# A change to a kernel

A Trainium2 kernel in raw Bass. Each change is traced through the code before it is run; then its result is given, and at the end why.

## The inputs

From the reference program:

~~~python
D_MODEL = 1024
BATCH = 1
SEQ = 256
DEPTH = 2
PLE_DIM = 256
N_NORMS = 6
EPS = 1e-6
D_RNN = 1024
N_RNN_BLOCKS = 16
RNN_BLOCK = D_RNN // N_RNN_BLOCKS
CONV_WIDTH = 4
LRU_C = 8.0
N_DIFF_HEADS = 8
DIFF_HEAD_DIM = 64
DIFF_V_DIM = 2 * DIFF_HEAD_DIM
D_QK = N_DIFF_HEADS * 2 * DIFF_HEAD_DIM
D_ATTN = N_DIFF_HEADS * DIFF_V_DIM
ROPE_THETA = 10000.0
Q_BLOCK = 128
D_FF = 3584
N_EXPERTS = 8
TOP_K = 2
N_DENSE_LAYERS = (DEPTH + 1) // 2
N_MOE_LAYERS = DEPTH // 2
D_IN = 2 * D_RNN + 2 * D_QK + D_ATTN + 2 * D_MODEL
SPLIT_POINTS = (D_RNN, 2 * D_RNN, 2 * D_RNN + D_QK, 2 * D_RNN + 2 * D_QK,
                2 * D_RNN + 2 * D_QK + D_ATTN, 2 * D_RNN + 2 * D_QK + D_ATTN + D_MODEL)
kernel_name = 'hybrid_rglru_diffattn_moe_block'
~~~

The reference program's inputs, by name, type and shape:

~~~text
x: float32 [1, 256, 1024]
p: float32 [2, 1, 256, 256]
positions: int32 [1, 256]
norm_g: float32 [2, 6, 1024]
w_in: float32 [2, 1024, 7168]
conv_w: float32 [2, 4, 1024]
conv_b: float32 [2, 1024]
lru_wa: float32 [2, 16, 64, 64]
lru_ba: float32 [2, 1024]
lru_wx: float32 [2, 16, 64, 64]
lru_bx: float32 [2, 1024]
lru_lam: float32 [2, 1024]
diff_lambda: float32 [2, 4, 64]
subln_g: float32 [2, 128]
w_proj_a: float32 [2, 1024, 1024]
w_proj_b: float32 [2, 1024, 1024]
w_out: float32 [2, 1024, 1024]
ffn_w_gate: float32 [1, 1024, 3584]
ffn_w_up: float32 [1, 1024, 3584]
ffn_w_down: float32 [1, 3584, 1024]
router_w: float32 [1, 1024, 8]
moe_w_gate: float32 [1, 8, 1024, 3584]
moe_w_up: float32 [1, 8, 1024, 3584]
moe_w_down: float32 [1, 8, 3584, 1024]
ple_w_proj: float32 [2, 256, 1024]
ple_w_gate: float32 [2, 1024, 1024]
~~~

## The kernel

This version passes the check below. Parts that the changes do not touch are left out, as marked.

~~~python
import math
from contextlib import ExitStack
import numpy as np
import concourse.bass as bass
from concourse import mybir
ALU = mybir.AluOpType
ACT = mybir.ActivationFunctionType
AX = mybir.AxisListType
F32 = mybir.dt.float32
F32R = mybir.dt.float32r
I32 = mybir.dt.int32
P = 128
D = 1024
# ... lines 14 to 16 left out
BLK = SEQ // P
# ... lines 18 to 20 left out
EPS = 1e-6
# ... lines 22 to 30 left out
CH = 2048
RAW = 6
HC = CH // 2
SPL = 3
MIX = 40
GU = 28
FFN = 42
PP0 = MIX
FFN0 = PP0 + 1
GATE0 = FFN0 + FFN
BASE = (0, GATE0 + 4)
PLEP1 = BASE[1] + MIX
MOE0 = PLEP1 + 1
# ... lines 44 to 54 left out
MOVING, HELD = 192, 0
assert FFN % RAW == 0 and FFN % SPL == 0
def bass_hybrid_rglru_diffattn_moe(nc, x, p, positions, norm_g, w_in, conv_w, conv_b, lru_wa, lru_ba, lru_wx,
# ... lines 58 to 61 left out
    with ctx:
        base0 = 16512
        cursor = [base0]
        def at(name, off, shape, dt=F32):
            return nc.alloc_sbuf_tensor_at(name, shape, dt, offset=off)
# ... lines 67 to 71 left out
        raw = [keep(f"raw{i}", [P, CH]) for i in range(RAW)]
        first = cursor[0]
        whi = [keep(f"whi{i}", [P, CH], F32R) for i in range(SPL)]
        wlo = [keep(f"wlo{i}", [P, CH], F32R) for i in range(SPL)]
# ... lines 76 to 105 left out
        def beside(off, phase):
            return off + (first + phase - off) % LANE
        arena = beside(cursor[0], MOVING)
        KB = 1024
        end = 229344
        a0 = arena
        HHL = at("HHL", a0, [P, 2, KT, SEQ], F32R)
        HH, HL = HHL[:, 0], HHL[:, 1]
# ... lines 114 to 120 left out
        o_rt = o_bd + 8 * KB
        T2 = at("T2", o_rt, [P, KT, SEQ])
        IG = at("IG", o_rt + 8 * KB, [P, KT, SEQ])
# ... lines 124 to 129 stand in the diff
        SQ = at("SQ", o_gel, [P, KT, SEQ])
        o_q = o_gel + 8 * KB
        Q = at("Q", o_q, [P, KT, SEQ])
        K = at("K", o_q + 8 * KB, [P, KT, SEQ])
        SGB = at("SGB", o_q + 8 * KB, [P, BLK, D])
        V = at("V", o_q + 16 * KB, [P, BLK, D])
        o_sga = o_q + 24 * KB
        SGA = at("SGA", o_sga, [P, BLK, D])
# ... lines 138 to 152 left out
        PP = (at("PP0", o_sga, [P, BLK, D]), at("PP1", o_q + 16 * KB, [P, BLK, D]))
        PHI = at("PHI", o_rt + 12 * KB, [P, PKT, SEQ], F32R)
        PLO = at("PLO", o_rt + 14 * KB, [P, PKT, SEQ], F32R)
        GROW = (at("GROW0", o_q, [P, D]), at("GROW1", a1 + 56 * KB, [P, D]), at("GROW2", o_q + 8 * KB, [P, D]),
                at("GROW3", o_q, [P, D]), at("GROW4", a0 + 12 * KB, [P, D]), at("GROW5", o_q + 8 * KB, [P, D]))
# ... lines 158 to 164 stand in the diff
        HTOK = at("HTOK", o_gel, [P, BLK, D])
        CMP = at("CMP", o_bd, [P, 2, BLK, EXPERTS, EXPERTS])
# ... lines 167 to 172 left out
        FACC = at("FACC", o_q, [P, BLK, D])
# ... lines 174 to 193 left out
        PLACE = at("PLACE", o_l + 512, [P, 5, BLK, EXPERTS])
# ... lines 195 to 203 left out
        def ssz(b, h):
            return STAT[:, 2 * b + h:2 * b + h + 1]
        def ssx(b, h):
            return STAT[:, 4 + 2 * b + h:5 + 2 * b + h]
        def stat(i, b):
            return STAT[:, 8 + 2 * i + b:9 + 2 * i + b]
        BZ, DZ, RZ, BX, DX, RC = range(6)
# ... lines 211 to 215 left out
        B = [ctx.enter_context(nc.psum_tensor(f"bank{i}", [P, 512], F32)) for i in range(8)]
        def sem(name):
            return ctx.enter_context(nc.semaphore(name))
        s_w = [sem(f"s_w{i}") for i in range(RAW)]
        s_hi = sem("s_hi")
        s_lo = sem("s_lo")
        s_pe = sem("s_pe")
# ... lines 223 to 232 left out
        s_dc = sem("s_dc")
# ... lines 234 to 236 left out
        s_g = sem("s_g")
# ... lines 238 to 282 left out
        s_z = sem("s_z")
        s_zq = sem("s_zq")
        s_zd = sem("s_zd")
        s_zh = sem("s_zh")
        s_zb = sem("s_zb")
        s_zs = sem("s_zs")
        s_zp = sem("s_zp")
        s_gz = sem("s_gz")
# ... lines 291 to 364 left out
        def straight(bank):
            return bank[:, :].rearrange("p (n a) -> p a n", a=2)
        def by_halves(row):
            return row.rearrange("p (a n) -> p a n", a=2)
# ... lines 369 to 377 stand in the diff
            return {2: 0, 4: 5, 5: 9}[n] + order(n, b, h)
        def part(q):
            return slice(512 + 256 * q, 768 + 256 * q)
        def hcount(m, b, h):
            return 4 * (m if m < 4 else m - 1) + 2 * b + h + 1
# ... lines 383 to 389 stand in the diff
        def rt1(n):
            return RT[:, n, :, 0:1]
        over, count, zero = RT[:, CNT, 0, :], RT[:, CNT, 1, :], RT[:, TMP, 0, :]
        Z_BANK = ((4, 5), (6, 7))
# ... lines 394 to 396 left out
        PP_BANK = ((0, 4), (1, 5))
        PP_LAST = (5, 0)
        T_BANK = (((4, 6), (5, 7)), ((2, 3), (2, 3)), ((2, 3), (2, 3)), ((6, 7), (2, 3)), ((2, 3), (2, 3)),
# ... lines 400 to 402 left out
        def _(sp):
            def load(b, jobs, src, k):
                if isinstance(jobs, int) and b + FFN * jobs < RAW:
                    pass
                else:
                    sp.wait_ge(s_lo, 2 * (b - RAW + 1) + 2 * FFN * jobs)
                sp.dma_start(raw[b % RAW][:, :].rearrange("p (k n) -> p k n", k=k), src).then_inc(s_w[b % RAW], 16)
# ... lines 410 to 453 left out
            gate, up = rows(ffn_w_gate[0]), rows(ffn_w_up[0])
# ... lines 455 to 485 left out
        def _(pool):
# ... lines 487 to 529 left out
            def power_z(n, b):
                pool.wait_ge(s_zb, 2 * n + b + 1)
                nc.gpsimd.tensor_tensor(stat(RZ, b), stat(BZ, b), MHALF[:, :], ALU.pow).then_inc(s_zs, 1)
            def power_x(m, b):
                pool.wait_ge(s_xb, 2 * m + b + 1)
                nc.gpsimd.tensor_tensor(stat(RC, b), stat(BX, b), MHALF[:, :], ALU.pow).then_inc(s_rc, 1)
            def gain_row(dst, layer, n, s):
                pool.dma_start(dst[:, :], norm_g[layer, n:n + 1].partition_broadcast(P)[:, 0, :]).then_inc(s, 16)
# ... lines 538 to 540 left out
            for b in range(BLK):
                power_z(0, b)
            for b in range(BLK):
                power_x(1, b)
            pool.wait_ge(f_l, FT // 2)
# ... lines 546 to 551 stand in the diff
            pool.wait_ge(s_bdz, 3)
            zeros = BD[:, 0, :, :].rearrange("p k n -> p (k n)")
            pool.dma_start(lists.rearrange("(j s) w -> s j w", s=TOKENS),
                           zeros[:, 0:2 * MAX_JOBS + 2].rearrange("p (j w) -> p j w", w=2)).then_inc(m_lz, 16)
# ... lines 556 to 568 stand in the diff
            pool.wait_ge(m_yd, 32)
            gates(1)
            exchange(1)
            pool.wait_ge(s_yb, 4)
            gain_row(GROW[3], 1, 1, s_g)
# ... lines 574 to 580 left out
            done = [0]
            g = nc.gpsimd
            def link(ins):
                done[0] += 1
                ins.then_inc(s_pc, 1)
                pool.wait_ge(s_pc, done[0])
# ... lines 587 to 606 left out
            def places():
                over_row, row = PLACE[:, 0], PLACE[:, 1]
# ... lines 609 to 622 left out
                late, rest_ = PLACE[:, 0, :, 0:2], PLACE[:, 0, :, 2:4]
# ... lines 624 to 687 left out
            for b in range(BLK):
                for h in range(2):
                    f = FACC[:, b, half(h)]
# ... lines 691 to 696 stand in the diff
            def link(ins):
                chain[0] += 1
                ins.then_inc(s_ac, 1)
                act.wait_ge(s_ac, chain[0])
            for s, n in ((m_s, 2), (m_y, 2)):
                act.sem_inc(s, n)
            def load(dst, src, s):
                act.dma_start(dst, src).then_inc(s, 16)
# ... lines 705 to 713 left out
            def hi(b, jobs=0, parts=range(2)):
                act.wait_ge(s_w[b % RAW], 16 * (b // RAW + 1) + 16 * (FFN // RAW) * jobs)
                for e in parts:
                    if not (isinstance(jobs, int) and b + FFN * jobs < SPL):
# ... lines 718 to 723 stand in the diff
            squared = []
            def square(src, sums, s):
                if squared:
                    act.wait_ge(*squared[-1])
                nc.scalar.activation(SQJ[:, 0:src.shape[-1]], src, ACT.Square, accum_out=sums).then_inc(s, 1)
                squared.append((s, sum(1 for done, _ in squared if done is s) + 1))
            def square_z(n, b, h):
                if n in (0, 3):
                    if b == 0:
                        act.wait_ge(s_z, (1 if n == 0 else 8) + h)
                    else:
                        act.wait_ge(s_pe, 2 * (BASE[n // 3] + 36 + 2 * h + 2))
                    square(B[Z_BANK[b][h]][:, :], ssz(b, h), s_zq)
                elif n == 1:
                    if (b, h) == (1, 1):
                        act.wait_ge(s_pe, 2 * (FFN0 + FFN))
                    else:
                        act.wait_ge(s_z, 3 + 2 * b + h)
                    square(B[Z_BANK[b][h]][:, :], ssz(b, h), s_zq)
                else:
                    act.wait_ge(s_zp, pcount(n, b, h))
                    src = FACC if n == 4 else Z[n // 3]
                    square(src[:, b, part(0) if n != 4 and (b, h) == (1, 1) else half(h)], ssz(b, h), s_zq)
            def root_z(n, b):
                act.wait_ge(s_zb, 2 * n + b + 1)
                halved = n in (2, 5) and b == 1
                if halved:
                    act.wait_ge(s_zd, n // 3 + 1)
                else:
                    act.wait_ge(s_zq, zcount(n, b, 1))
                nc.scalar.activation(stat(DZ, b), LAST[:, 0:1] if halved else ssz(b, 1), ACT.Sqrt, bias=stat(BZ, b),
                                     scale=1.0 / D).then_inc(s_zs, 1)
            def square_x(m, b):
                for h in range(2):
                    if m:
                        act.wait_ge(s_xn, xcount(m - 1, b, h))
                    else:
                        act.wait_ge(s_ldx[b], 16)
                    square(X[:, b, half(h)], ssx(b, h), s_xq)
            def root_x(m, b):
                act.wait_ge(s_xb, 2 * m + b + 1)
                act.wait_ge(s_xq, 4 * m + 2 * b + 2)
                nc.scalar.activation(stat(DX, b), ssx(b, 1), ACT.Sqrt, bias=stat(BX, b),
                                     scale=1.0 / D).then_inc(s_xs, 1)
            def gained(m, b, h, dst, s):
                layer, n = m // 3, 2 * (m % 3)
                act.wait_ge(s_tp, tcount(m, b, h))
                bank = B[T_BANK[m][b][h]]
# ... lines 772 to 776 left out
            def high(m, b, h):
                gained(m, b, h, HH, s_hh)
# ... lines 779 to 806 left out
            def table(f):
                if tables[0]:
                    act.wait_ge(s_tb, tables[0])
                tables[0] += 1
                nc.scalar.activation(JUNK[:, :], EPSC[:, :], f).then_inc(s_tb, 1)
# ... lines 812 to 819 left out
            def gate_functions(layer, j):
                for t in (2 * j, 2 * j + 1):
                    act.wait_ge(s_gt, KT * layer + t + 1)
                    bank = B[3 if t % 2 == 0 else 7]
# ... lines 824 to 835 left out
            def evict(layer, c, blk):
# ... lines 837 to 840 left out
                src = straight(B[unit_bank(unit(c, blk))])
# ... lines 842 to 846 left out
                else:
# ... lines 848 to 852 left out
                    dst = SGA if c < 24 else SGB
# ... lines 854 to 951 left out
            def gate_part(layer, jobs, q):
                if q == 0:
                    act.wait_ge(s_zh, layer + 1)
                else:
                    act.wait_ge(s_pe, 2 * ((MOE0 if layer else GATE0) + 4) + 2 * FFN * jobs)
                act.wait_ge(s_rc, 6 * layer + 6)
                nc.scalar.activation(Z[layer][:, 1, part(q)], B[PP_LAST[q]][:, 0:256], ACT.Sigmoid,
                                     scale=stat(RC, 1)).then_inc(s_pg, 1)
            def gate(layer, jobs, b, h):
                n = 3 * layer + 2
                if b == 0:
                    act.wait_ge(s_z, (10 if layer else 6) + h)
                else:
                    act.wait_ge(s_pe, 2 * ((MOE0 if layer else GATE0) + 2 * h + 2) + 2 * FFN * jobs)
                act.wait_ge(s_rc, 2 * n + b + 1)
                nc.scalar.activation(by_halves(Z[layer][:, b, half(h)]), straight(B[PP_BANK[b][h]]), ACT.Sigmoid,
                                     scale=stat(RC, b)).then_inc(s_pg, 1)
# ... lines 969 to 989 left out
            def dense(s, b, it):
                for n in range(2):
                    nb = b + n + SPL
                    act.wait_ge(s_w[nb % RAW], 16 * (nb // RAW + 1) + 32 * it)
                    for e in range(2):
                        act.wait_ge(s_pe, 2 * (b + n) + e + 1 + 24 * it)
                        r = slice(HC * e, HC * e + HC)
                        nc.scalar.activation(whi[nb % SPL][:, r], raw[nb % RAW][:, r], ACT.Copy).then_inc(s_hi, 1)
# ... lines 998 to 1001 left out
                nc.scalar.activation(FH[:, bass.ds(2 * s, 2), :] if not isinstance(s, int) else pair(FH, s),
                                     FA[:, q, :].rearrange("p (t s) -> p t s", t=2), ACT.Copy).then_inc(f_h, 1)
# ... lines 1004 to 1015 left out
            root_z(1, 0)
            square_z(1, 1, 0)
            high(2, 0, 0)
            hi(GATE0 + 1)
            square_z(1, 1, 1)
# ... lines 1021 to 1047 stand in the diff
            high(3, 1, 1)
            for b in range(BLK):
                square_x(3, b)
            hi(BASE[1] + 2)
# ... lines 1052 to 1074 left out
            def first_high(u):
                act.wait_ge(r_t, u + 1)
                nc.scalar.activation(XGH[:, 4 * u:4 * u + 4, :],
                                     B[TURN_BANK[u]][:, :].rearrange("p (t s) -> p t s", t=4),
                                     ACT.Copy).then_inc(m_gh, 1)
# ... lines 1080 to 1090 left out
            def job(j, last):
                nc.scalar.activation(JUNK[:, :], EPSC[:, :], ACT.Silu)
                for c in range(FFN):
                    if c == FFN - 1:
                        act.wait_ge(s_pe, 2 * (MOE0 + FFN) + 2 * FFN * j)
# ... lines 1096 to 1107 left out
                    if c - 1 in TURN_M:
                        f = TURN_M.index(c - 1)
                        act.wait_ge(m_t, 7 * j + f + 1)
                        nc.scalar.activation(ATH[:, 4 * f:4 * f + 4, :], B[6][:, :].rearrange("p (t s) -> p t s", t=4),
                                             ACT.Copy).then_inc(m_th, 1)
                    if c in TURN_X:
                        u = TURN_X.index(c)
                        act.wait_ge(m_g, 2 * j + u + 1)
                        nc.scalar.activation(XGH[:, 4 * u:4 * u + 4, :],
                                             B[7][:, :].rearrange("p (t s) -> p t s", t=4), ACT.Copy).then_inc(m_gh, 1)
# ... lines 1118 to 1120 left out
            table(ACT.Sqrt)
            square_z(4, 0, 0)
            square_z(4, 0, 1)
            root_z(4, 0)
# ... lines 1125 to 1153 stand in the diff
            chain = [0]
            def mark(ins):
                chain[0] += 1
                ins.then_inc(s_dc, 1)
                return chain[0]
            def link(ins):
                dve.wait_ge(s_dc, mark(ins))
            v = nc.vector
            def pair(t, i):
                return t[:, 2 * i:2 * i + 2, :]
            def bank2(n):
                return B[n][:, :].rearrange("p (t s) -> p t s", t=2)
# ... lines 1166 to 1175 stand in the diff
            def gcol(layer, n, t):
                i = (layer * N_NORMS + n) * KT + t
                return V1[:, i:i + 1]
            def rest(m, b, h):
                layer, n = m // 3, 2 * (m % 3)
                dve.wait_ge(s_hh, hcount(m, b, h))
                bank = B[T_BANK[m][b][h]]
                for i in range(4):
                    t = 4 * h + i
                    ins = v.scalar_tensor_tensor(out=HL[:, t, P * b:P * b + P], in0=bank[:, P * i:P * i + P],
                                                 scalar=gcol(layer, n, t), in1=HH[:, t, P * b:P * b + P].bitcast(F32),
                                                 op0=ALU.mult, op1=ALU.subtract)
                ins.then_inc(s_hl, 1)
# ... lines 1189 to 1209 stand in the diff
                dve.wait_ge(s_xq, 4 * m + 2 * b + 1)
                link(v.tensor_scalar(stat(BX, b), ssx(b, 0), 1.0 / D, EPS, ALU.mult, ALU.add))
                dve.wait_ge(s_xq, 4 * m + 2 * b + 2)
                v.scalar_tensor_tensor(out=stat(BX, b), in0=ssx(b, 1), scalar=1.0 / D, in1=stat(BX, b), op0=ALU.mult,
                                       op1=ALU.add).then_inc(s_xb, 1)
            def bias_x(m, b):
                dve.wait_ge(s_xq, 4 * m + 2 * b + 1)
                v.tensor_scalar(stat(BX, b), ssx(b, 0), 1.0 / D, EPS, ALU.mult, ALU.add).then_inc(s_xb, 1)
            def inverse_x(m, b):
                dve.wait_ge(s_xs, 2 * ROOTS.index(m) + b + 1)
                v.reciprocal(stat(RC, b), stat(DX, b)).then_inc(s_rc, 1)
# ... lines 1221 to 1223 left out
            last_g = [[0, 0], [0, 0]]
            def gain_z(n, b, h):
                if n in (0, 1, 3):
                    dve.wait_ge(s_zq, zcount(n, b, h))
                    src = straight(B[Z_BANK[b][h]])
                else:
                    dve.wait_ge(s_zp, pcount(n, b, h))
                    src = by_halves((FACC if n == 4 else Z[n // 3])[:, b, half(h)])
                dve.wait_ge(s_g, 16 * (n + 1))
                dst = ZGB[n] if b == 1 and n in ZGB else ZG[n]
                if b == 1 and n not in ZGB:
                    dve.wait_ge(s_xn, xcount(n, 0, h))
                last_g[b][h] = mark(v.tensor_tensor(by_halves(dst[:, half(h)]), src, by_halves(GROW[n][:, half(h)]),
# ... lines 1237 to 1243 stand in the diff
                dve.wait_ge(s_dc, last_g[b][h])
                v.scalar_tensor_tensor(out=X[:, b, half(h)], in0=src[:, half(h)], scalar=stat(RZ, b),
                                       in1=X[:, b, half(h)], op0=ALU.mult, op1=ALU.add).then_inc(s_xn, 1)
            def add_z(n, b):
                inverse_z(n, b)
                for h in range(2):
                    add_half(n, b, h)
            def scaled(dst, n):
                src = B[n][:, :].rearrange("p (t n a) -> p t a n", t=2, a=2)
# ... lines 1253 to 1297 left out
            def rotate(layer, i):
                n = 8 * layer + i
                dst = pair(Q, i) if i < 4 else pair(K, i - 4)
# ... lines 1301 to 1365 left out
            def gated(layer, c, blk):
# ... lines 1367 to 1372 left out
                gate = by_halves((SGA if c < 32 else SGB)[:, blk, half(c % 4 // 2)])
# ... lines 1374 to 1454 left out
            def embedded(layer, b, h):
                i = 5 * layer + order(2, b, h)
                dve.wait_ge(s_pp, 4 * layer + 4)
                dve.wait_ge(s_pg, i)
# ... lines 1459 to 1478 stand in the diff
            magic = 1.5 * 2.0 ** 23
            link(v.tensor_scalar(TT[:, 1, :], TT[:, 0, :], 1.0 / (2 * math.pi), None, ALU.mult))
# ... lines 1481 to 1535 left out
            def dense(s, b, it):
                q = (b - FFN0) // 2 % 2
                fs, fa = (t[:, q, :].rearrange("p (t s) -> p t s", t=2) for t in (FS, FA))
                for n in range(2):
# ... lines 1540 to 1549 left out
                    else:
# ... lines 1551 to 1557 left out
                        part = fa if n else fs
# ... lines 1559 to 1582 left out
            lo_half(GATE0 + 1, 0)
            gain_z(1, 1, 1)
            add_z(1, 1)
            lo_half(GATE0 + 1, 1)
            rest(2, 0, 1)
# ... lines 1588 to 1621 stand in the diff
            mixer(1)
            split_p(1)
            gain_z(3, 0, 0)
            bias_z(3, 0)
            lo(BASE[1] + MIX - 1)
# ... lines 1627 to 1632 left out
            def tokens(b, h):
                dve.wait_ge(s_rc, 9 + b)
                v.scalar_tensor_tensor(out=HTOK[:, b, half(h)], in0=X[:, b, half(h)], scalar=stat(RC, b),
                                       in1=HROW[:, half(h)], op0=ALU.mult, op1=ALU.mult).then_inc(r_ht, 1)
# ... lines 1637 to 1692 left out
            def job(j, last):
                for c in range(FFN):
# ... lines 1695 to 1700 left out
                    if c in PAIRED:
# ... lines 1702 to 1704 left out
                        dve.wait_ge(s_pe, 2 * (MOE0 + up + 1) + 2 * FFN * j)
# ... lines 1706 to 1727 left out
            def combined(i):
                dve.wait_ge(m_p, i + 1)
                f = FACC[:, i // 2, half(i % 2)]
                v.tensor_tensor(f, f, B[i][:, :], ALU.add).then_inc(s_zp, 1)
# ... lines 1732 to 1734 left out
            gain_z(4, 0, 0)
            bias_z(4, 0)
# ... lines 1737 to 1772 stand in the diff
            mm = nc.tensor.matmul
            def turns(row):
                return row.rearrange("p (a n) -> p n a", a=2)
            def three_turned(dst, w, x, sl_w, sl_x, start, stop):
# ... lines 1777 to 1781 left out
            def three(dst, w, x, sl_w, sl_x, weights_stay, start, stop):
                wh, wl = w[0][sl_w], w[1][sl_w]
                xh, xl = x[0][sl_x], x[1][sl_x]
                if not weights_stay and dst.shape[-1] == 512:
                    return three_turned(dst, w, x, sl_w, sl_x, start, stop)
                if weights_stay:
                    xh, xl = turns(xh), turns(xl)
                terms = ((wh, xh), (wh, xl), (wl, xh)) if weights_stay else ((xh, wh), (xh, wl), (xl, wh))
                for n, (a, b) in enumerate(terms):
# ... lines 1791 to 1798 stand in the diff
                for k in range(KT):
                    if k % 4 == 0:
                        split(b, k // 4, jobs, turns)
                    if ready:
# ... lines 1803 to 1807 left out
                    if k % 4 == 3:
                        ins.then_inc(s_pe, 1)
            def chunk8_joined(b, banks, it):
                for k in range(KT):
# ... lines 1812 to 1819 left out
                    if k % 4 == 3:
                        ins.then_inc(s_pe, 1)
            def chunk8_first(b, m, bank, jobs=0):
# ... lines 1823 to 1834 left out
                for k in range(KT):
                    if k % 4 == 0:
                        pe.wait_ge(s_hl, hcount(m, 1, k // 4))
                    for t in range(2):
                        cols = slice(256 * k + P * t, 256 * k + P * t + P)
                        ins = mm(out[t], whi[b % SPL][:, cols], turns(HL[:, k, :]), start=False, stop=k == KT - 1,
# ... lines 1841 to 1853 stand in the diff
                    if middle and k == 1:
                        middle()
                return ins
            def tokens8_first(b, m, blk, h, bank, release, jobs, middle=None):
# ... lines 1858 to 1869 left out
                for k in range(4):
                    ins = mm(B[bank][:, :], HL[:, 4 * h + k, x], turns(whi[b % SPL][:, half(k)]), start=False,
                             stop=h == 1 and k == 3, skip_group_check=True)
                    if release and k % 2 == 1:
                        ins.then_inc(s_pe, 1)
                return ins
            def turn_x(m, b, h, free=None):
                if m:
                    pe.wait_ge(s_xn, xcount(m - 1, b, h))
                else:
                    pe.wait_ge(s_ldx[b], 16)
                if m in (1, 2) and b == 1:
                    pe.wait_ge(s_hl, hcount(m, 0, h))
                if m == 4 and b == 1:
                    pe.wait_ge(s_hf, h + 1)
                for i in range(4):
                    t = 4 * h + i
                    ins = nc.tensor.transpose(B[T_BANK[m][b][h]][:, P * i:P * i + P], X[:, b, P * t:P * t + P],
                                              IDENT[:, :])
                ins.then_inc(s_tp, 1)
            def idle_work(bank, n):
                for _ in range(n):
                    mm(B[bank][:, 0:SEQ], ONES[:, :], COS[:, :], start=True, stop=True)
# ... lines 1893 to 1915 left out
            def gate_products(layer, t):
# ... lines 1917 to 1923 left out
                bank = B[3 if t % 2 == 0 else 7]
# ... lines 1925 to 1991 left out
            def values_first(layer):
                b, m = BASE[layer], 3 * layer
                for blk in range(BLK):
# ... lines 1995 to 1997 left out
                    for n in range(2):
                        pe.wait_ge(s_hh, hcount(m, blk, n))
                        for k in range(4):
                            if k % 2 == 0:
                                split(b + n, k // 2)
                            for w in (whi, wlo):
                                mm(B[blk][:, :], HH[:, 4 * n + k, x], turns(w[(b + n) % SPL][:, half(k)]),
                                   start=n == 0 and k == 0 and w is whi, stop=False, skip_group_check=True)
# ... lines 2006 to 2012 stand in the diff
                                     stop=n == 1 and k == 3, skip_group_check=True)
                            if blk == 1 and k % 2 == 1:
                                ins.then_inc(s_pe, 1)
# ... lines 2016 to 2024 left out
            def mixer(layer):
                b = BASE[layer]
                for c in range(MIX - 4):
                    bank = c % 3
# ... lines 2029 to 2081 left out
            def embed(layer):
                b = (PP0, PLEP1)[layer]
                pe.wait_ge(s_pl, layer + 1)
                for blk in range(BLK):
                    for h in range(2):
                        last = (blk, h) == (1, 1)
                        for k in range(PKT):
# ... lines 2089 to 2092 left out
                            if last:
                                ins.then_inc(s_pe, 1)
                        if not last:
                            ins.then_inc(s_pz, 1)
                        if (blk, h) == (0, 1):
                            turn_x(3 * layer + 1, 1, 0)
                            if layer:
                                turn_x(4, 1, 1)
                                logits(0)
                                logits(1)
                        if (blk, h, layer) == (1, 0, 0):
# ... lines 2104 to 2129 stand in the diff
            merge_out(0)
            embed(0)
            def dense(s, b, it):
# ... lines 2133 to 2163 left out
            for d in range(12):
                pe.wait_ge(f_l, d + 1)
                for k in range(2):
# ... lines 2167 to 2169 left out
                    ins.then_inc(s_pe, 1)
            pe.wait_ge(f_l, 14)
            for blk in range(BLK):
                for h in range(2):
                    for d in (12, 13):
                        for k in range(2):
                            ins = down(d, k, blk, h)
                            if (blk, h) == (1, 1):
                                ins.then_inc(s_pe, 1)
                    if (blk, h) != (1, 1):
                        ins.then_inc(s_z, 1)
                    if (blk, h) == (1, 0):
# ... lines 2182 to 2189 stand in the diff
            def ranks():
                pe.wait_ge(r_sel, 1)
# ... lines 2192 to 2216 left out
            with pe.Fori(0, jobs) as j:
                for c in range(FFN):
# ... lines 2219 to 2222 left out
                    if c < WIDE:
                        g, part = c // 8, c % 8
# ... lines 2225 to 2234 left out
                    elif c < GU:
                        f, part = c // 4, c % 4
                        bank = 2 * (f % 2) + part // 2
# ... lines 2238 to 2296 left out
def kernel(**inputs):
# ... lines 2298 to 2306 left out
    for name, a in given.items():
        arrays[f"in_{name}_dram"] = a
        args.append(nc.dram_tensor(f"in_{name}_dram", a.shape, _mybir.dt.from_np(a.dtype), kind="ExternalInput").ap())
    args.append(nc.dram_tensor("out_0_dram", (1, SEQ, D), F32, kind="ExternalOutput").ap())
# ... lines 2311 to 2313 left out
~~~

## The check

Each version is built for the chip and then run in the instruction-level simulator with its race detector on. The run must end, and the outputs must be finite and agree with the reference within bounds. A version can fail by a data race, a semaphore race, a deadlock, NaN or inf, wrong values, a read of memory that it has not written, or a refusal by the build. The simulator fills memory that was never written with NaN and refuses most reads of bytes that still belong to an earlier tile.

## Change 1, to the kernel above

~~~diff
--- before.py
+++ after.py
@@ -124,6 +124,9 @@
         SC = at("SC", o_bd, [P, 2, 3 * SEQ])
         WT = at("WT", o_rt, [P, 2, 3 * P])
         OSQ = at("OSQ", o_rt + 8 * KB, [P, 2, SEQ])
+        o_late = beside(o_rt, HELD)
+        whi.append(at("whi_late", o_late, [P, CH], F32R))
+        wlo.append(at("wlo_late", o_late + 8 * KB, [P, CH], F32R))
         o_gel = o_rt + 16 * KB
         GEL = at("GEL", o_gel, [P, KT, SEQ])
         U = at("U", o_gel, [P, KT, SEQ])
@@ -158,7 +161,7 @@
         ZG = (at("ZG0", o_q + 4 * KB, [P, D]), at("ZG1", a1 + 60 * KB, [P, D]), at("ZG2", o_q + 12 * KB, [P, D]),
               at("ZG3", o_q + 4 * KB, [P, D]), at("ZG4", a0 + 52 * KB, [P, D]), at("ZG5", o_q + 12 * KB, [P, D]))
         ZGB = {2: at("ZGB2", o_q + 16 * KB, [P, D]), 5: at("ZGB5", o_sga, [P, D])}
-        SQR = (at("SQR0", o_q + 20 * KB, [P, 256]), at("SQR1", o_sga + 4 * KB, [P, 256]))
+        SQR = (at("SQR0", o_q + 20 * KB, [P, 512]), at("SQR1", o_sga + 4 * KB, [P, 256]))
         Z = (at("Z0", o_q, [P, BLK, D]), at("Z1", a0 + 16 * KB, [P, BLK, D]))
         HF = at("HF", o_rt, [P, KT, SEQ])
         HROW = at("HROW", o_rt + 8 * KB, [P, D])
@@ -369,9 +372,9 @@
         def half(h):
             return slice(512 * h, 512 * h + 512)
         def order(n, b, h):
-            return 2 * b + h + 1 if n in (1, 4) else 2 * h + b + 1
+            return 2 * h + b + 1 if n in (0, 3) else 2 * b + h + 1
         def zcount(n, b, h):
-            return 4 * n + order(n, b, h)
+            return 4 * n + order(n, b, h) - (1 if n > 2 or (n, b) == (2, 1) else 0)
         def xcount(n, b, h):
             return 4 * n + 2 * b + h + 1
         def pcount(n, b, h):
@@ -383,7 +386,7 @@
         def tcount(m, b, h):
             return 4 * m + 2 * b + h + 1
         block = ctx.enter_context(nc.Block())
-        ROOTS = (0, 2, 4, 5)
+        ROOTS = (0, 4, 5)
         LG, RANK, O1, O2, W1, W2, RK, CNT, TMP = range(9)
         def rt(n):
             return RT[:, n, :, :]
@@ -546,6 +549,18 @@
             gain_row(GROW[1], 0, 3, s_g)
             pool.wait_ge(s_pe, 2 * (FFN0 + FFN))
             gain_row(GROW[2], 0, 5, s_g)
+            for b in range(BLK):
+                power_x(2, b)
+            def gained_rows(n, dst, src, row):
+                pool.wait_ge(s_zp, n)
+                nc.gpsimd.tensor_tensor(dst, src, row, ALU.mult).then_inc(s_gz, 1)
+            pool.wait_ge(s_g, 48)
+            gained_rows(1, ZG[2][:, half(0)], Z[0][:, 0, half(0)], GROW[2][:, half(0)])
+            power_z(2, 0)
+            gained_rows(3, ZGB[2][:, half(0)], Z[0][:, 1, half(0)], GROW[2][:, half(0)])
+            gained_rows(4, ZGB[2][:, part(0)], Z[0][:, 1, part(0)], GROW[2][:, part(0)])
+            power_z(2, 1)
+            gained_rows(5, ZGB[2][:, part(1)], Z[0][:, 1, part(1)], GROW[2][:, part(1)])
             pool.wait_ge(s_pe, 2 * (GATE0 + 2))
             pool.memset(BD[:, :, :, :], 0.0).then_inc(s_bdz, 1)
             pool.memset(RIN[:, :, 0:3], 0.0).then_inc(s_bdz, 1)
@@ -556,13 +571,6 @@
             pool.dma_start(y_rows[TOKENS * (EXPERTS - 1):SLOTS, :].rearrange("(j s) d -> s j d", s=TOKENS),
                            zeros.unsqueeze(1).to_broadcast([P, MAX_EXTRA + 1, D])).then_inc(m_yd, 16)
             pool.dma_start(y_rows[SLOTS:SLOTS + 1, :], zeros[0:1, :]).then_inc(m_yd, 16)
-            pool.wait_ge(s_g, 48)
-            for b in range(BLK):
-                pool.wait_ge(s_zp, b + 1)
-                nc.gpsimd.tensor_tensor(by_halves((ZGB[2] if b else ZG[2])[:, half(0)]), by_halves(Z[0][:, b, half(0)]),
-                                        by_halves(GROW[2][:, half(0)]), ALU.mult).then_inc(s_gz, 1)
-            for b in range(BLK):
-                power_z(2, b)
             for b in range(BLK):
                 power_x(3, b)
             pool.wait_ge(m_lz, 16)
@@ -691,6 +699,7 @@
                     nc.gpsimd.tensor_tensor(f, f, FTWO[:, b, half(h)], ALU.add).then_inc(m_fa, 1)
             pool.wait_ge(s_zp, 9)
             gain_row(GROW[5], 1, 5, s_g)
+            power_z(5, 0)
         @block.scalar
         def _(act):
             chain = [0]
@@ -718,6 +727,12 @@
                         act.wait_ge(s_pe, 2 * (b - SPL) + e + 1 + 2 * FFN * jobs)
                     r = slice(HC * e, HC * e + HC)
                     nc.scalar.activation(whi[b % SPL][:, r], raw[b % RAW][:, r], ACT.Copy).then_inc(s_hi, 1)
+            def hi_late(b, jobs=0):
+                act.wait_ge(s_w[b % RAW], 16 * (b // RAW + 1) + 16 * (FFN // RAW) * jobs)
+                act.wait_ge(s_pe, 2 * (b - 3) + 2 * FFN * jobs)
+                for e in range(2):
+                    r = slice(HC * e, HC * e + HC)
+                    nc.scalar.activation(whi[SPL][:, r], raw[b % RAW][:, r], ACT.Copy).then_inc(s_hi, 1)
             def gcol(layer, n, t):
                 i = (layer * N_NORMS + n) * KT + t
                 return V1[:, i:i + 1]
@@ -1021,27 +1036,24 @@
             root_z(1, 1)
             high(2, 0, 1)
             hi(GATE0 + 2)
+            table(ACT.Sigmoid)
             high(2, 1, 0)
             high(2, 1, 1)
+            hi_late(GATE0 + 3)
             for b in range(BLK):
                 square_x(2, b)
-            for b in range(BLK):
-                root_x(2, b)
-            hi(GATE0 + 3)
-            table(ACT.Sigmoid)
             gate(0, 0, 0, 0)
+            gate(0, 0, 0, 1)
+            square_z(2, 0, 0)
+            square_z(2, 0, 1)
             gate(0, 0, 1, 0)
-            square_z(2, 0, 0)
             hi(BASE[1], parts=(0,))
-            gate(0, 0, 0, 1)
-            square_z(2, 1, 0)
-            square_z(2, 0, 1)
+            high(3, 0, 0)
+            gate_part(0, 0, 0)
             hi(BASE[1], parts=(1,))
-            gate_part(0, 0, 0)
+            gate_part(0, 0, 1)
+            square_z(2, 1, 1)
             hi(BASE[1] + 1, parts=(0,))
-            square_z(2, 1, 1)
-            high(3, 0, 0)
-            gate_part(0, 0, 1)
             high(3, 0, 1)
             hi(BASE[1] + 1, parts=(1,))
             high(3, 1, 0)
@@ -1125,29 +1137,28 @@
             hi(MOE0 + 2, jobs, (0,))
             high(5, 0, 0)
             high(5, 0, 1)
+            hi(MOE0 + 2, jobs, (1,))
+            hi_late(MOE0 + 3, jobs)
             square_z(4, 1, 0)
             square_z(4, 1, 1)
             root_z(4, 1)
-            hi(MOE0 + 2, jobs, (1,))
+            square_x(5, 0)
+            root_x(5, 0)
             high(5, 1, 0)
             high(5, 1, 1)
-            square_x(5, 0)
-            root_x(5, 0)
             square_x(5, 1)
             root_x(5, 1)
-            hi(MOE0 + 3, jobs)
             table(ACT.Sigmoid)
             gate(1, jobs, 0, 0)
+            gate(1, jobs, 0, 1)
             square_z(5, 0, 0)
+            square_z(5, 0, 1)
             gate(1, jobs, 1, 0)
+            gate_part(1, jobs, 0)
             square_z(5, 1, 0)
-            gate(1, jobs, 0, 1)
-            gate_part(1, jobs, 0)
-            square_z(5, 0, 1)
             square_z(5, 1, 1)
             gate_part(1, jobs, 1)
             table(ACT.Sqrt)
-            root_z(5, 0)
             root_z(5, 1)
         @block.vector
         def _(dve):
@@ -1166,10 +1177,11 @@
             def lo(b, jobs=0):
                 for e in range(2):
                     lo_half(b, e, jobs)
-            def lo_half(b, e, jobs=0):
+            def lo_half(b, e, jobs=0, late=False):
                 dve.wait_ge(s_hi, 2 * b + e + 1 + 2 * FFN * jobs)
                 r = slice(HC * e, HC * e + HC)
-                v.tensor_tensor(wlo[b % SPL][:, r], raw[b % RAW][:, r], whi[b % SPL][:, r].bitcast(F32),
+                i = SPL if late else b % SPL
+                v.tensor_tensor(wlo[i][:, r], raw[b % RAW][:, r], whi[i][:, r].bitcast(F32),
                                 ALU.subtract).then_inc(s_lo, 1)
             for s, n in ((f_g, 2), (f_a, 2), (m_a, 2), (m_tl, 1)):
                 dve.sem_inc(s, n)
@@ -1189,21 +1201,23 @@
             def bias_z(n, b):
                 dve.wait_ge(s_zq, zcount(n, b, 0))
                 v.tensor_scalar(stat(BZ, b), ssz(b, 0), 1.0 / D, EPS, ALU.mult, ALU.add).then_inc(s_zb, 1)
-            by_power = [0, 0]
             def mean_z(n, b):
                 dve.wait_ge(s_zq, zcount(n, b, 0))
                 link(v.tensor_scalar(stat(BZ, b), ssz(b, 0), 1.0 / D, EPS, ALU.mult, ALU.add))
                 dve.wait_ge(s_zq, zcount(n, b, 1))
                 return v.scalar_tensor_tensor(out=stat(BZ, b), in0=ssz(b, 1), scalar=1.0 / D, in1=stat(BZ, b),
                                               op0=ALU.mult, op1=ALU.add)
-            def bias_last(n):
-                if n == 5:
-                    mean_z(n, 1).then_inc(s_zb, 1)
-                else:
-                    by_power[1] = mark(mean_z(n, 1))
-            def mean_last(n):
-                dve.wait_ge(s_zd, n // 3 + 1)
-                dve.wait_ge(s_dc, by_power[1])
+            def squared_rows(b):
+                z = Z[0][:, b, half(0)]
+                dve.wait_ge(s_zp, pcount(2, b, 0))
+                return mark(v.tensor_tensor_reduce(SQR[0][:, :], z, z, 1.0, 0.0, ALU.mult, ALU.add, ssz(b, 0)))
+            def mean_of_three(done):
+                dve.wait_ge(s_dc, done)
+                link(v.tensor_scalar(stat(BZ, 1), ssz(1, 0), 1.0 / D, EPS, ALU.mult, ALU.add))
+                dve.wait_ge(s_zq, zcount(2, 1, 1))
+                link(v.scalar_tensor_tensor(out=stat(BZ, 1), in0=ssz(1, 1), scalar=1.0 / D, in1=stat(BZ, 1),
+                                            op0=ALU.mult, op1=ALU.add))
+                dve.wait_ge(s_zd, 1)
                 v.scalar_tensor_tensor(out=stat(BZ, 1), in0=LAST[:, 0:1], scalar=1.0 / D, in1=stat(BZ, 1),
                                        op0=ALU.mult, op1=ALU.add).then_inc(s_zb, 1)
             def mean_x(m, b):
@@ -1237,7 +1251,7 @@
                                                     ALU.mult))
             def inverse_z(n, b):
                 dve.wait_ge(s_zs, 2 * n + b + 1)
-                if n not in (0, 2):
+                if n not in (0, 2) and (n, b) != (5, 0):
                     link(v.reciprocal(stat(RZ, b), stat(DZ, b)))
             def add_half(n, b, h):
                 src = ZGB[n] if b == 1 and n in ZGB else ZG[n]
@@ -1459,20 +1473,17 @@
                 z = Z[layer][:, b, half(h)]
                 v.tensor_tensor(z, z, PP[layer][:, b, half(h)], ALU.mult).then_inc(s_zp, 1)
             def embedded_part(layer, q):
-                n = 3 * layer + 2
                 dve.wait_ge(s_pg, 5 * layer + 4 + q)
                 z = Z[layer][:, 1, part(q)]
-                ins = v.tensor_tensor(z, z, PP[layer][:, 1, part(q)], ALU.mult)
-                ins.then_inc(s_zp, 1)
-                dve.wait_ge(s_zp, pcount(n, 1, 1) + q)
-                if q == 0:
-                    dve.wait_ge(s_g, 16 * (n + 1))
-                else:
-                    v.tensor_tensor_reduce(SQR[layer][:, :], z, z, 1.0, 0.0, ALU.mult, ALU.add,
+                v.tensor_tensor(z, z, PP[layer][:, 1, part(q)], ALU.mult).then_inc(s_zp, 1)
+                dve.wait_ge(s_zp, pcount(3 * layer + 2, 1, 1) + q)
+                if q:
+                    v.tensor_tensor_reduce(SQR[layer][:, 0:256], z, z, 1.0, 0.0, ALU.mult, ALU.add,
                                            LAST[:, 0:1]).then_inc(s_zd, 1)
-                    if n == 2:
-                        mean_last(n)
-                last_g[1][1] = mark(v.tensor_tensor(ZGB[n][:, part(q)], z, GROW[n][:, part(q)], ALU.mult))
+            def gain_part(q):
+                dve.wait_ge(s_g, 96)
+                last_g[1][1] = mark(v.tensor_tensor(ZGB[5][:, part(q)], Z[1][:, 1, part(q)], GROW[5][:, part(q)],
+                                                    ALU.mult))
             dve.wait_ge(s_ld0, 16 * N_LD0)
             link(v.tensor_copy(POSF[:, :], POSI[:, :]))
             link(v.tensor_scalar(TT[:, 0, :], POSF[:, :], IFR[:, 0:1], None, ALU.mult))
@@ -1588,34 +1599,36 @@
             lo(GATE0 + 2)
             rest(2, 1, 0)
             rest(2, 1, 1)
+            for e in range(2):
+                lo_half(GATE0 + 3, e, late=True)
             for b in range(BLK):
-                bias_x(2, b)
-            for b in range(BLK):
-                inverse_x(2, b)
-            lo(GATE0 + 3)
+                mean_x(2, b)
             embedded(0, 0, 0)
-            embedded(0, 1, 0)
             embedded(0, 0, 1)
-            lo_half(BASE[1], 0)
+            gain_z(2, 0, 1)
             mean_z(2, 0).then_inc(s_zb, 1)
-            gain_z(2, 0, 1)
             inverse_z(2, 0)
             dve.wait_ge(s_gz, 1)
             add_half(2, 0, 0)
             add_half(2, 0, 1)
+            embedded(0, 1, 0)
+            done = squared_rows(1)
+            lo_half(BASE[1], 0)
+            rest(3, 0, 0)
+            embedded_part(0, 0)
             lo_half(BASE[1], 1)
-            embedded_part(0, 0)
-            bias_last(2)
             embedded_part(0, 1)
+            mean_of_three(done)
             lo_half(BASE[1] + 1, 0)
             inverse_z(2, 1)
             dve.wait_ge(s_gz, 2)
             add_half(2, 1, 0)
+            dve.wait_ge(s_gz, 4)
             add_half(2, 1, 1)
             lo_half(BASE[1] + 1, 1)
-            for b in range(BLK):
-                for h in range(2):
-                    rest(3, b, h)
+            rest(3, 0, 1)
+            rest(3, 1, 0)
+            rest(3, 1, 1)
             for b in range(BLK):
                 mean_x(3, b)
             lo(BASE[1] + 2)
@@ -1737,36 +1750,37 @@
             gain_z(4, 0, 1)
             add_z(4, 0)
             lo_half(MOE0 + 1, 1, jobs)
+            rest(5, 0, 0)
+            lo_half(MOE0 + 2, 0, jobs)
+            rest(5, 0, 1)
+            lo_half(MOE0 + 2, 1, jobs)
             combined(2)
             combined(3)
-            rest(5, 0, 0)
+            lo_half(MOE0 + 3, 0, jobs, True)
             gain_z(4, 1, 0)
+            bias_z(4, 1)
             gain_z(4, 1, 1)
-            bias_z(4, 1)
-            inverse_z(4, 1)
-            add_half(4, 1, 0)
-            rest(5, 0, 1)
-            add_half(4, 1, 1)
-            lo_half(MOE0 + 2, 0, jobs)
-            rest(5, 1, 0)
-            lo_half(MOE0 + 2, 1, jobs)
-            rest(5, 1, 1)
+            lo_half(MOE0 + 3, 1, jobs, True)
+            add_z(4, 1)
             bias_x(5, 0)
             inverse_x(5, 0)
+            rest(5, 1, 0)
+            rest(5, 1, 1)
             bias_x(5, 1)
             inverse_x(5, 1)
-            lo(MOE0 + 3, jobs)
             embedded(1, 0, 0)
             gain_z(5, 0, 0)
-            bias_z(5, 0)
+            embedded(1, 0, 1)
+            gain_z(5, 0, 1)
+            mean_z(5, 0).then_inc(s_zb, 1)
+            add_z(5, 0)
             embedded(1, 1, 0)
             gain_z(5, 1, 0)
-            embedded(1, 0, 1)
-            gain_z(5, 0, 1)
             embedded_part(1, 0)
-            bias_last(5)
+            gain_part(0)
+            mean_z(5, 1).then_inc(s_zb, 1)
             embedded_part(1, 1)
-            add_z(5, 0)
+            gain_part(1)
             add_z(5, 1)
         @block.tensor
         def _(pe):
@@ -1791,8 +1805,9 @@
                     ins = mm(dst, a, b, start=start and n == 0, stop=stop and n == 2, skip_group_check=True)
                 return ins
             A = slice(None)
-            def wslot(b):
-                return whi[b % SPL], wlo[b % SPL]
+            def wslot(b, late=False):
+                i = SPL if late else b % SPL
+                return whi[i], wlo[i]
             def split(b, e, jobs=0, turns=0):
                 pe.wait_ge(s_lo, 2 * b + e + 1 + 2 * FFN * jobs + 24 * turns)
             def chunk8(b, x, bank, ready=None, jobs=0, turns=0):
@@ -1841,13 +1856,13 @@
                                  skip_group_check=True)
                     if k % 4 == 3:
                         ins.then_inc(s_pe, 1)
-            def tokens8(b, x, blk, k0, bank, release, ready=None, jobs=0, middle=None):
+            def tokens8(b, x, blk, k0, bank, release, ready=None, jobs=0, middle=None, late=False):
                 for k in range(4):
                     if k % 2 == 0:
                         split(b, k // 2, jobs)
                     if ready:
                         ready(k0 + k)
-                    ins = three(B[bank][:, :], wslot(b), x, (A, half(k)), (A, k0 + k, slice(P * blk, P * blk + P)),
+                    ins = three(B[bank][:, :], wslot(b, late), x, (A, half(k)), (A, k0 + k, slice(P * blk, P * blk + P)),
                                 False, k0 + k == 0, k0 + k == KT - 1)
                     if release and k % 2 == 1:
                         ins.then_inc(s_pe, 1)
@@ -2006,7 +2021,6 @@
                             if layer and (blk, n, k) == (0, 1, 1):
                                 turn_x(m, 1, 0)
                                 turn_x(m, 1, 1)
-                    for n in range(2):
                         pe.wait_ge(s_hl, hcount(m, blk, n))
                         for k in range(4):
                             ins = mm(B[blk][:, :], HL[:, 4 * n + k, x], turns(whi[(b + n) % SPL][:, half(k)]), start=False,
@@ -2104,26 +2118,35 @@
                             turn_x(1, 1, 1)
             def embed_gates(b, jobs, layer):
                 m = 3 * layer + 2
+                x = (HH, HL)
                 tokens8_first(b, m, 0, 0, PP_BANK[0][0], False, jobs)
-                tokens8_first(b + 1, m, 0, 1, PP_BANK[0][0], False, jobs, lambda: turn_x(m, 1, 0)).then_inc(s_z, 1)
-                turn_x(m, 1, 1)
+                if layer == 0:
+                    tokens8_first(b + 1, m, 0, 1, PP_BANK[0][0], False, jobs, lambda: turn_x(m, 1, 0)).then_inc(s_z, 1)
+                    turn_x(m, 1, 1)
+                    tokens8(b + 2, x, 0, 0, PP_BANK[0][1], False, None, jobs)
+                    tokens8(b + 3, x, 0, 4, PP_BANK[0][1], False, None, jobs, None, True).then_inc(s_z, 1)
+                else:
+                    tokens8_first(b + 1, m, 0, 1, PP_BANK[0][0], False, jobs).then_inc(s_z, 1)
+                    tokens8(b + 2, x, 0, 0, PP_BANK[0][1], False, None, jobs)
+                    tokens8(b + 3, x, 0, 4, PP_BANK[0][1], False, None, jobs, lambda: turn_x(m, 1, 0),
+                            True).then_inc(s_z, 1)
+                    turn_x(m, 1, 1)
                 tokens8_first(b, m, 1, 0, PP_BANK[1][0], True, jobs)
                 tokens8_first(b + 1, m, 1, 1, PP_BANK[1][0], True, jobs)
-                tokens8(b + 2, (HH, HL), 0, 0, PP_BANK[0][1], False, None, jobs)
-                tokens8(b + 3, (HH, HL), 0, 4, PP_BANK[0][1], False, None, jobs).then_inc(s_z, 1)
+                if layer == 0:
+                    turn_x(3, 0, 0)
+                    turn_x(3, 0, 1)
                 for q in range(2):
                     if q:
                         pe.wait_ge(s_pg, 5 * layer + 1)
                     for k in range(KT):
                         if k % 2 == 0:
                             split(b + 2 + k // 4, k % 4 // 2, jobs)
-                        ins = three(B[PP_LAST[q]][:, 0:256], wslot(b + 2 + k // 4), (HH, HL),
+                        ins = three(B[PP_LAST[q]][:, 0:256], wslot(b + 2 + k // 4, k >= 4), (HH, HL),
                                     (A, slice(512 * (k % 4) + 256 * q, 512 * (k % 4) + 256 * q + 256)),
                                     (A, k, slice(P, 2 * P)), False, k == 0, k == KT - 1)
                         if q and k % 2 == 1:
                             ins.then_inc(s_pe, 1)
-                        if layer == 0 and q and k == 6:
-                            turn_x(3, 0, 0)
                     if q == 0:
                         ins.then_inc(s_zh, 1)
             mixer(0)
@@ -2182,8 +2205,6 @@
                         turn_x(2, 0, 0)
                         turn_x(2, 0, 1)
             embed_gates(GATE0, 0, 0)
-            turn_x(3, 0, 1)
-            idle_work(4, 2)
             mixer(1)
             merge_out(1)
             embed(1)
~~~

### Trace

1. Hunks in order.
- `whi_late`/`wlo_late` are a fourth weight pair at `o_late`, over `o_rt`.
- `SQR0` grows to 512 columns.
- `order`, `zcount` and `ROOTS` are renumbered.
- Pool gains `power_x(2, b)`, four `gained_rows` and two `power_z(2, ·)` ahead of the BD memset, loses the old block, and gets `power_z(5, 0)`.
- ACT gets `hi_late` and reordered gates, squares and roots for both layers.
- DVE gets the late `lo_half`, `squared_rows`, `mean_of_three`, `gain_part` and new orders.
- PE gets `tokens8(late)`, the HL pass of `values_first` inside its `n` loop, a reordered `embed_gates` and earlier `turn_x(3, 0, ·)`; `idle_work(4, 2)` goes.

2. `s_zq` counts. Norm 2 now has three ACT squares: (0,0), (0,1), (1,1). `zcount` gives 8+1=9, 8+2=10 and 8+4-1=11. (2,1,0) would be 10, but nobody waits on it: `mean_of_three` uses `done` for that half. Norm 3 starts at 12+1-1=12. Norm 5 runs 20, 21, 22, 23, and ACT issues (0,0), (0,1), (1,0), (1,1). The counts agree.

3. `s_zp` and `s_pg`. With order `2*b+h+1`, layer 0 gives embedded (0,0)=1, (0,1)=2, (1,0)=3, parts 4 and 5. Pool waits for 1, 3, 4, 5. The gates on ACT are issued (0,0), (0,1), (1,0), part 0, part 1, matching `s_pg` 1 to 5. Layer 1 gives `s_zp` 10 to 14; `square_z(5,1,1)` waits for 13, which `embedded_part(1, 0)` supplies. These fit.

4. `s_xs`, `s_rc`, `s_xb`. Norm 2 loses both `root_x` and `inverse_x`; `ROOTS` loses the 2, so m=4 waits from 3 and m=5 from 5. Pool supplies `s_rc` 5 and 6 once `s_xb` reaches 5 and 6, from `mean_x(2, b)`. The gates wait for 5 and 6. Could `mean_x(3, b)` overwrite BX before Pool has read it? DVE has by then passed `s_pg` 5, and `gate_part` waited for `s_rc` 6. Ordered.

5. The late weight, layer 0. With FFN=42, PP0=40, FFN0=41, GATE0=83. `hi_late(86)` waits for `s_pe` 2*83=166, the end of all FFN chunks including the down products. Those consumed whatever DVE and ACT staged for FFN. `s_hi` receives chunk 86 after chunk 85 and before 87, and `s_lo` does likewise, so `split(86, …)` needs 173 and 174. The operands are F32R, 2048 columns, as for the other slots. The pair takes 16 KiB from `o_late`; any lane shift spills into `o_gel`, where GEL, U, SQ and HTOK are idle then. Next writers of `o_rt` include T2 and IG in mixer 1, fed by PE products issued after the gate reads.

6. Ordinary slots afterwards. Chunk 87 uses slot 0, last held by chunk 84, and waits for 2*84+1=169. Chunk 88 waits on chunk 85. Chunk 89 uses slot 2, last held by 83, and waits for chunk 86, which is later. PE releases 83 and 84 in the block-1 `tokens8_first` calls and 85, 86 at odd k of q=1, in that order. No slot is reused early.

7. Does layer 0 of `embed_gates` stall? PE reaches `turn_x(2, 1, ·)` before chunks 85 and 86. ACT runs `high(2, 1, 0)`, `high(2, 1, 1)` and only then `hi_late`; DVE runs both rests and then the late `lo_half`. PE fills banks 0 and 4 for block 0, then 1 for block 1, then waits in `turn_x(3, 0, 0)` for `s_xn` 9. That needs `add_half(2, 0, 0)`, hence `s_gz` 1, `s_zs` 5, and `mean_z(2, 0)`, hence squares 9 and 10, which ACT issues right after gates (0,0) and (0,1). Those need `s_z` 6 and 7, both posted earlier by PE. No cycle.

8. `turn_x(3, 0, h)` makes ACT overwrite HH earlier: `high(3, 0, 0)` runs during the q loop. Its columns are 0..127; the q loop reads `slice(P, 2 * P)`. Block 0 of chunks 83 to 86 was issued before the transposes, and matmuls complete in program order, so `s_tp` covers those reads. `rest(3, 0, 0)` writes the same columns of HL. Banks 6 and 7 were last read for norm 1, ahead of the X additions. No overlap.

9. DVE and Pool tail of norm 2. `squared_rows(1)` writes ssz(1, 0) and 2 KiB at `o_q+20K`; ZGB2 ends exactly there and PP0 starts at 24K. `mean_of_three` waits on `done`, on 11 and on `s_zd` 1, links both partial sums, and posts `s_zb` 6. Pool's `power_z(2, 1)` follows `gained_rows(4)`, whose input is `embedded_part(0, 0)`; nothing DVE does before `s_zb` 6 waits on Pool beyond `s_gz` 1. The last add waits for `s_gz` 4, so parts 0 and 1 are both present. The rows multiply the same elements as the former `by_halves` views. Pool touches SBUF only.

10. `values_first`. Now each n does hi, lo, then HL. `stop` falls at n=1, k=3, and releases come two per n in chunk order. At n=0 PE waits for `s_hl` 13, posted by `rest(3, 0, 0)`. At n=1 the transposes need `s_xn` 11 and 12, from `add_half(2, 1, ·)`, reached before `rest(3, 0, 1)`. Chunk 88's first half is split before those additions, the second after, and k=2 asks for the second. Progress holds. Bank 0 is still read by `gate_part(0, 0, 1)`; the guard would stand in the left-out lines 1995 to 1997. A total `s_pg` 5 there is unaffected by the reordering, but those lines are not printed.

11. Layer 1. `rest(5, 0, ·)` now precedes `combined(2)` and `combined(3)`, and all precede `add_z(4, 1)`, whose `s_xn` gates `turn_x(5, 1, 0)`. That transpose sits at k=1 of chunk MOE0+3, whose split comes before `add_z(4, 1)` on DVE and before `square_z(4, 1, ·)` on ACT. `root_x(5, 0)` then waits for `bias_x(5, 0)`, after `add_z(4, 1)`, which needs only the earlier `root_z(4, 1)`. No cycle.

12. Norm 5 mixes engines on `s_zs`: Pool posts 11 and ACT posts 12. Could ACT come first? `root_z(5, 1)` waits for `s_zb` 12, from `mean_z(5, 1)`, which DVE issues after `add_z(5, 0)` waited for `s_zs` 11. Closed. `inverse_z` skips the reciprocal for (5, 0), correct since `pow` with MHALF writes RZ itself. `gain_part` marks twice; the second count includes the first. LAST is written before `s_zd` 2, on which the halved root waits.

13. The late pair in layer 1 waits for `s_pe` of every job chunk, `2*MOE0 + 84*jobs`. HF is dead by then. FTWO, read by Pool in the final additions, has its address in left-out lines, so overlap with `o_rt` cannot be decided.

14. Weighing: counts, slots, banks and waits agree wherever printed. The riskiest new access is the late weight over `o_rt`; `act.wait_ge(s_pe, 2 * (b - 3) + 2 * FFN * jobs)` closes it for PE-fed users, with FTWO's place unseen. The forecast is a pass, with a data race as the remaining risk.

Verdict before the run: it passes the check (chance of passing: 75 in 100).

### Result

The version read memory that it had not written, or went out of bounds.

~~~text
RuntimeError: Attempt to read data for sbuf tensor GROW4_128 (id: 85) accessed memory that's potentially conflicting with
  - HHL_91 (line 66, 
~~~

## Trying a fix

The message, cut after `HHL_91`, says that a read of `GROW4` met bytes of `HHL`. `HHL` spans `a0` to `a0 + 16 * KB`; its second 8 KiB is `HL`, so `HL` tiles 4 to 7 fill the last 4 KiB, exactly `GROW4` at `a0 + 12 * KB`. `rest(5, 0, 1)` writes those four tiles. Change 1 put it ahead of `gain_z(4, 1, 0)` and `gain_z(4, 1, 1)`, which still read both halves of `GROW[4]`; before, it followed them. `rest(5, 0, 0)` writes only tiles 0 to 3 and may stay early. The repair must finish both gain reads before `rest(5, 0, 1)`. They need `combined(2)` and `combined(3)`, so those move up too. `bias_z(4, 1)` need not. The other printed `GROW` rows start outside `HHL`, or have no reordered read.

~~~diff
--- before.py
+++ after.py
@@ -1753,12 +1753,13 @@
             rest(5, 0, 0)
             lo_half(MOE0 + 2, 0, jobs)
+            combined(2)
+            combined(3)
+            gain_z(4, 1, 0)
+            gain_z(4, 1, 1)
+            dve.wait_ge(s_dc, last_g[1][1])
             rest(5, 0, 1)
             lo_half(MOE0 + 2, 1, jobs)
-            combined(2)
-            combined(3)
             lo_half(MOE0 + 3, 0, jobs, True)
-            gain_z(4, 1, 0)
             bias_z(4, 1)
-            gain_z(4, 1, 1)
             lo_half(MOE0 + 3, 1, jobs, True)
             add_z(4, 1)
~~~

The wait on `last_g[1][1]` covers both marked gain reads, so `HL` tiles 4 to 7 are written only afterwards. No count changes: `s_zp`, `s_hl` and `s_lo` keep their order of increments. The combined sums stood before `rest(5, 0, 0)` in the passing kernel, so their products should not depend on the moved rest. What remains is a second fault later in norm 5, or an unseen overlap of the late weights with `FTWO`. A pass is more likely than not. Chance of passing: 77 in 100.

The patched version passed the check.

The run confirms that `GROW4` is read before `HL` tiles 4 to 7 are overwritten; the patched version was not run on a chip. The patch cures the fault. It gives up part of the early order: `rest(5, 0, 1)`, `lo_half(MOE0 + 2, 1, jobs)` and `lo_half(MOE0 + 3, 0, jobs, True)` now follow both gains. The added `s_dc` wait was not tested alone. The try's "start outside `HHL`" rests, for rows placed from `o_q` or `a1`, on left-out lines.

## Why change 1 failed

The deciding rule is that a buffer may be overwritten only after its last reader has finished; it follows from the printed offsets and order. Before change 1, both gains came first, and the link in `inverse_z(4, 1)` waited past their `s_dc` marks. By that code a chip would also be harmed: wrong gains for block 1, 512 of the 1024, would enter `X` (not run).

The trace in hindsight. Step 11 went wrong. It wrote that "`rest(5, 0, ·)` now precedes `combined(2)` and `combined(3)`, and all precede `add_z(4, 1)`", then asked only whether the semaphores could stall and ended "No cycle." It did not check the destination bytes of the moved `rest`.

Both placements and the read of `GROW[n]` in `gain_z` are printed. Since both gains wait for the `s_zp` counts that `combined(2)` and `combined(3)` post, the step's own sentence already put the moved write ahead of live reads.

Step 8 asked about columns of HH and HL but not about aliases. Step 14's list of what agrees "wherever printed" left out aliased buffers, so its forecast falls with step 11, and its risk ranking pointed at `o_rt` instead of `a0`. Step 9 also slipped, without harm, in writing that nothing DVE does before `s_zb` 6 waits on Pool beyond `s_gz` 1: `inverse_z(2, 0)` waits for `s_zs` 5, which Pool posts in `power_z(2, 0)`, ahead of its later `gained_rows`. The counts in steps 2 and 12 hold on recount.

To carry over. When a change moves a write ahead of other work on the same queue, compute the write's byte range and compare it with every tensor aliased there that the overtaken instructions, or instructions of other engines ordered only through them, still read or write; matching semaphore counts do not show this.
